# A change to a kernel

A Trainium2 kernel in raw Bass. Each change is traced through the code before it is run; then its result is given, and at the end why.

## The inputs

From the reference program:

~~~python
D_MODEL = 1024
BATCH = 1
SEQ = 512
DEPTH = 1
DEC_BATCH = 1
DEC_SEQ = 64
PAST_LEN = 1024
CHUNK = 64
Q_BLOCK = 128
FOX_HEADS = D_MODEL // 128
FOX_DH = 64
DIFF_HEADS = D_MODEL // 256
DIFF_DH = 64
FOX_W = FOX_HEADS * FOX_DH
DIFF_W = DIFF_HEADS * 2 * DIFF_DH
MIX_W = FOX_W + DIFF_W
IN_W = 3 * FOX_W + FOX_HEADS + 3 * DIFF_W
REL_BUCKETS = 32
REL_MAX_DIST = 128
PEER_HEADS = 8
PEER_KEYS = 128
PEER_EXPERTS = PEER_KEYS * PEER_KEYS
PEER_QDIM = 256
PEER_TOPK = 16
PEER_BLOCK = 128
LN_EPS = 1e-5
NEG_INF = -1e30
DEEP_ALPHA = (2 * DEPTH) ** 0.25
DEEP_BETA = (8 * DEPTH) ** -0.25
kernel_name = "hybrid_fox_diffattn_peer_stream_step"
_drawn_inputs = setup_inputs
def setup_inputs(seed: int = 0) -> dict:
    key = jax.random.key(seed)
    ks = jax.random.split(key, 32)
    f32 = jnp.float32
    nrm = lambda k, shape, s=1.0: jax.random.normal(k, shape, f32) * s
    col_scale = jnp.concatenate([
        jnp.ones((2 * FOX_W,), f32), jnp.full((FOX_W,), DEEP_BETA, f32),
        jnp.ones((FOX_HEADS + 2 * DIFF_W,), f32), jnp.full((DIFF_W,), DEEP_BETA, f32)])
    return {
        "x_prompt": nrm(ks[0], (BATCH, SEQ, D_MODEL)),
        "x_sample": nrm(ks[1], (DEC_BATCH, DEC_SEQ, D_MODEL)),
        "cache_fox_k": nrm(ks[2], (DEPTH, DEC_BATCH, PAST_LEN, FOX_HEADS, FOX_DH)),
        "cache_fox_v": nrm(ks[3], (DEPTH, DEC_BATCH, PAST_LEN, FOX_HEADS, FOX_DH), DEEP_BETA),
        "cache_fox_logf": jax.nn.log_sigmoid(jax.random.uniform(ks[4], (DEPTH, DEC_BATCH, PAST_LEN, FOX_HEADS), f32, 1.0, 5.0)),
        "cache_diff_k": nrm(ks[5], (DEPTH, DEC_BATCH, PAST_LEN, DIFF_HEADS, 2 * DIFF_DH)),
        "cache_diff_v": nrm(ks[6], (DEPTH, DEC_BATCH, PAST_LEN, DIFF_HEADS, 2 * DIFF_DH), DEEP_BETA),
        "w_in": nrm(ks[7], (DEPTH, D_MODEL, IN_W), D_MODEL ** -0.5) * col_scale,
        "b_f": jax.random.uniform(ks[8], (DEPTH, FOX_HEADS), f32, 1.0, 4.0),
        "lam_q1": nrm(ks[9], (DEPTH, DIFF_DH), 0.1),
        "lam_k1": nrm(ks[10], (DEPTH, DIFF_DH), 0.1),
        "lam_q2": nrm(ks[11], (DEPTH, DIFF_DH), 0.1),
        "lam_k2": nrm(ks[12], (DEPTH, DIFF_DH), 0.1),
        "subln_g": 1.0 + nrm(ks[13], (DEPTH, 2 * DIFF_DH), 0.02),
        "w_out": nrm(ks[14], (DEPTH, MIX_W, D_MODEL), MIX_W ** -0.5 * DEEP_BETA),
        "rel_bias": nrm(ks[15], (REL_BUCKETS, DIFF_HEADS), 0.5),
        "ln1_g": 1.0 + nrm(ks[16], (DEPTH, D_MODEL), 0.02),
        "ln1_b": nrm(ks[17], (DEPTH, D_MODEL), 0.02),
        "ln2_g": 1.0 + nrm(ks[18], (DEPTH, D_MODEL), 0.02),
        "ln2_b": nrm(ks[19], (DEPTH, D_MODEL), 0.02),
        "peer_wq": nrm(ks[20], (DEPTH, D_MODEL, PEER_HEADS * PEER_QDIM), D_MODEL ** -0.5),
        "peer_subkeys": nrm(ks[21], (DEPTH, PEER_HEADS, 2, PEER_KEYS, PEER_QDIM // 2), (PEER_QDIM // 2) ** -0.5),
        "peer_u": nrm(ks[22], (DEPTH, PEER_EXPERTS, D_MODEL), D_MODEL ** -0.5),
        "peer_v": nrm(ks[23], (DEPTH, PEER_EXPERTS, D_MODEL), DEEP_BETA),
    }
def setup_inputs(seed=0):
    import zlib
    import numpy as np
    out = dict(_drawn_inputs(seed))
    spreads = {}
    factors = {'cache_fox_logf': 12.473,
     'lam_q1': 3.017,
     'lam_k1': 4.803,
     'subln_g': 2.709,
     'ln2_g': 8.337,
     'ln2_b': 8.215,
     'cache_fox_k': 2.668}
    for name, (base, spread) in spreads.items():
        noise = np.random.default_rng([zlib.crc32(name.encode()), seed]).standard_normal(out[name].shape)
        drawn = base * np.exp(spread * noise) if base else spread * noise
        out[name] = __import__('jax').numpy.asarray(drawn.astype(out[name].dtype))
    for name, factor in factors.items():
        out[name] = (out[name] * factor).astype(out[name].dtype)
    return out
~~~

## The kernel

This version passes the check below. Parts that the changes do not touch are left out, as marked.

~~~python
from contextlib import ExitStack
import math
import numpy as np
import concourse.bass as bass
from concourse import mybir
ALU = mybir.AluOpType
ACT = mybir.ActivationFunctionType
AX = mybir.AxisListType
F32 = mybir.dt.float32
U32 = mybir.dt.uint32
P = 128
D = 1024
KT = D // P
SEQ, DEC, PAST = 512, 64, 1024
NBP = SEQ // P
NB = NBP + 1
FOX_HEADS, DH = 8, 64
GROUPS = 8
MATS = 2 * GROUPS
SKEYS = PAST + P
QSCALE = DH ** -0.5
MASKED = -1e30 / QSCALE
HEADS, NKEYS, TOPK = 8, 128, 16
HALVES = 2 * HEADS
CAND = TOPK * TOPK
SLOTS = HEADS * TOPK
NEG_MAX = -3.0e38
EPS = 1e-5
ALPHA = 2.0 ** 0.25
LAM_INIT = 0.8 - 0.6 * math.exp(-0.3 * 0)
BUCKETS, MAX_DIST = 32, 128
REACH = PAST + P
FLEN = REACH + SEQ
TPL = 2 * SEQ - P
PROMPT_PART = (REACH - (SEQ - P) - (P - 1), TPL + P - 1, P)
SAMPLE_PART = (P - (DEC - 1), PAST + DEC + DEC - 1, DEC)
SETUP_ROWS = 4
FCH = FLEN // SETUP_ROWS
SMP = NBP
LAST = NB - 1
WRING = 5
HELD = 4
X_STEPS, O_STEPS, W_STEPS = 13, 14, HEADS + 2
H_STEPS, O0_STEPS = 6, 9
def parts_of(p):
    return ((0, 1), (1, 3), (3, 8)) if p == 0 else ((0, 4), (4, 8)) if p == SMP else ((0, 8),)
def t_plan(p):
    plan, ends = [], {h1 - 1: n for n, (_, h1) in enumerate(parts_of(p))}
    rounds = [(r if r < HEADS else None, r - 1 if r else None) for r in range(HEADS + 1)]
    if p == 0:
        rounds = [(0, None), (None, 0), (1, None)] + rounds[2:]
    for r in rounds:
        plan += [("round", r, s) for s in range(4)]
        if r[1] in ends:
            plan += [("decode", ends[r[1]], s) for s in range(5)]
    return plan
def t0_marks():
    out = []
    for steps, lo, hi in ((4, -27.3, -27.0), (4, -26.9, -26.5), (5, -25.2, -24.8), (4, -24.5, -22.0), (4, -21.0, 2.0),
                          (4, 4.0, 7.0), (5, 7.0, 10.0), (25, 10.0, 38.0)):
        out += [lo + (k + 0.5) * (hi - lo) / steps for k in range(steps)]
    return out
PART_BASE = [sum(len(parts_of(q)) for q in range(p)) for p in range(NB + 1)]
def part_at(p, at):
    if p == SMP:
        return PART_BASE[NB]
    return PART_BASE[p] + 1 + next(n for n, (_, h1) in enumerate(parts_of(p)) if at < h1 * TOPK)
PART_STARTS = {(p, h0 * TOPK if p < SMP else 0) for p in range(NB) for h0, _ in parts_of(p)}
URING, VRING = 6, 6
U_MORE, V_MORE = ((368, 1), (438, 2)), ((360, 3), (430, 3))
D_MORE = ((432, 8),)
GRP = 4
MARKS = 16
DRING = 8
JSLOTS = NBP * SLOTS + DEC
U_LAG, H_LAG = 3, 2
D_LAG = U_LAG + H_LAG + GRP - 1
V_LAG = D_LAG + 3
V_AT = V_LAG - U_LAG
J_STEPS = JSLOTS + V_LAG
def part_of(k):
    return min(k // SLOTS, NBP)
def on_tensor(k):
    p = part_of(k)
    at = k - p * SLOTS
    if p == SMP:
        return True
    if at < 3:
        return False
    if 350 <= k < 380:
        return k % 2 == 0
    lo, hi = (52, 116) if p == SMP - 1 else (62, 122)
    return lo <= at < hi or k % 3 != 2
X_PSUM = 440
PE_COUNT = [0]
for _k in range(JSLOTS):
    PE_COUNT.append(PE_COUNT[-1] + on_tensor(_k))
def ring_plan(count, first, more):
    order, had, last, plan, n = list(range(first)), {}, {}, [], first
    more = dict(more)
    for k in range(count):
        if k in more:
            order = list(range(n, n + more[k])) + order
            n += more[k]
        b = order.pop(0)
        order.append(b)
        plan.append((b, last.get(b), had.get(b, 0)))
        last[b], had[b] = k, had.get(b, 0) + 1
    return plan
U_PLAN = ring_plan(JSLOTS, URING, U_MORE)
V_PLAN = ring_plan(JSLOTS, VRING, V_MORE)
D_PLAN = ring_plan(PE_COUNT[JSLOTS], DRING, [(PE_COUNT[k], n) for k, n in D_MORE])
U_BUFS, V_BUFS = (first + sum(n for _, n in more) for first, more in ((URING, U_MORE), (VRING, V_MORE)))
def nkeys(p):
    return PAST + DEC if p == SMP else (p + 1) * P
def rounds_of(p):
    t = -(-nkeys(p) // P)
    return [(c, min(4, t - c)) for c in range(0, t, 4)]
def mats(p):
    return GROUPS if p == SMP else MATS
def a_steps(p):
    return 3 * (GROUPS - 1) + 10 if p == SMP else MATS + 5
def a_end(p):
    return MATS * p + mats(p)
BAND = 32
BIAS_ROW = SEQ + P - 1
T_ROUNDS = [mats(p) * len(rounds_of(p)) for p in range(NB)]
BLOCK_1 = (5, 26), (26, 54), (54, 65), (65, 81), (70, 122)
BLOCKS = (-30, 6), (6, 46), (46, 60), (60, 78), (66, 121)
def mid_slots(p):
    x, a = (BLOCK_1 if p == 1 else BLOCKS)[0:2]
    return range((p - 1) * SLOTS + x[1], (p - 1) * SLOTS + a[1] - 4)
MID_OF = {k: p for p in range(1, SMP) for k in mid_slots(p)}
T_BASE = [sum(T_ROUNDS[:p]) for p in range(NB + 1)]
def spans():
    out = [("j", 0, J_STEPS, 0.0, float(J_STEPS))]
    for p in range(NB):
        if p == 0:
            x, a, o, w, t = (-100.0, -72.0), (-79.2, -45.0), (-45.0, -30.0), (-30.0, -20.0), (-27.3, 40.0)
            out.append(("h", 0, H_STEPS, -58.5, -46.0))
        elif p == SMP:
            x, a, o, w, t = (335.0, 361.0), (361.0, 403.0), (403.0, 417.0), (417.0, 433.0), (422.0, 488.0)
        else:
            x, a, o, w, t = ((p - 1) * SLOTS + np.array(BLOCK_1 if p == 1 else BLOCKS)).astype(float)
            out.append(("c", p, 1, x[1], x[1] + 1.0))
        out += [("x", p, X_STEPS) + tuple(x), ("a", p, a_steps(p)) + tuple(a), ("o", p, O_STEPS if p else O0_STEPS) + tuple(o),
                ("w", p, W_STEPS) + tuple(w), ("t", p, len(t_plan(p))) + tuple(t)]
        end = float(min((p + 1) * SLOTS, JSLOTS) + V_LAG)
        late = 4.0 if p == SMP - 1 else 0.0
        out.append(("f", p, 1, end + 1.0 + late, end + 2.0 + late))
        rows = 433.0 if p == SMP - 2 else end + 4.0 + late if p > SMP - 2 else (p + 1) * SLOTS + 78.0
        out.append(("n", p, 2, rows, rows + (3.0 if p in (1, SMP) else 10.0)))
    out.append(("c", 0, 2, 434.0, 446.0))
    return out
def weave(lanes):
    marks = []
    for name, p, steps, lo, hi in spans():
        marks += [(m, name, p) for m in (t0_marks() if (name, p) == ("t", 0) else
                                         [lo + (k + 0.5) * (hi - lo) / steps for k in range(steps)])]
    live = {}
    for _, name, p in sorted(marks):
        if name in lanes:
            if (name, p) not in live:
                live[name, p] = lanes[name](p)
            next(live[name, p])
    for lane in live.values():
        assert next(lane, None) is None
EARLY = 14
EARLY_AT = {("wo", 4): 6, ("wo", 5): 1, ("wo", 6): 1, ("wo", 7): 1, ("wq", 0): 1, ("wq", 1): 1, ("wq", 2): 1, ("wq", 3): 1, ("wq", 4): 1}
def x_tiles(p):
    return [("qk", i) for i in range(EARLY if p == 1 else 0, MATS)] + [("wv", i) for i in range(HELD, 8)]
def y_tiles(p):
    att = []
    if p == SMP:
        for g in range(GROUPS):
            att += [("ck", g), ("cv", g)]
    return att + [("wo", i) for i in range(KT)] + [("wq", i) for i in range(HALVES)]
STREAM = [(p,) + t for p in range(NB) for t in x_tiles(p) + y_tiles(p)]
WHERE = {t: n for n, t in enumerate(STREAM)}
def build(nc, a, o, scr):
    with ExitStack() as ctx:
        def sb(name, shape, dt=F32):
            return ctx.enter_context(nc.sbuf_tensor(name, shape, dt))
        def sem(name):
            return ctx.enter_context(nc.semaphore(name))
# ... lines 186 to 213 left out
        NK = PAST + DEC
        logit_s = [kv[:, n * NK:(n + 1) * NK] for n in range(2)]
        pT_s = [kv[:, 2 * NK + n * SKEYS:2 * NK + (n + 1) * SKEYS].rearrange("p (c q) -> p c q", q=P) for n in range(2)]
        late = 2 * NK + 2 * SKEYS
# ... lines 218 to 273 left out
        acc = ctx.enter_context(nc.psum_tensor("acc", [P, D], F32))
        mixer = ctx.enter_context(nc.psum_tensor("mixer", [P, 6 * 512], F32))
# ... lines 276 to 376 left out
        def wait(eng, semaphore, value):
            if value > 0:
                eng.wait_ge(semaphore, value)
        class Chain:
            def __init__(self, eng, semaphore):
                self.eng, self.sem, self.n = eng, semaphore, 0
            def link(self, ins):
                self.n += 1
                ins.then_inc(self.sem, 1)
                self.eng.wait_ge(self.sem, self.n)
        def slot(p, kind, i):
            return wring[:, WHERE[(p, kind, i)] % WRING, :]
        def landed(pe, p, kind, i):
            if p == 1 and kind == "qk" and i < EARLY:
                pe.wait_ge(early_in[i], 16)
                return early[i]
            n = WHERE[(p, kind, i)]
            pe.wait_ge(w_in[n % WRING], 16 * (n // WRING + 1))
            return wring[:, n % WRING, :]
        def on_scalar(m):
            return m < FOX_HEADS or m % 2 == 0
        def head_out(eng, p, m):
            if p == SMP:
                eng.wait_ge(oA_out, 12 * SMP + m + 1)
            elif on_scalar(m):
                eng.wait_ge(oA_out, 12 * p + (m + 1 if m < FOX_HEADS else FOX_HEADS + (m - FOX_HEADS) // 2 + 1))
            else:
                eng.wait_ge(oD_out, 4 * p + (m - FOX_HEADS) // 2 + 1)
        def row_added(eng, k):
            if on_tensor(k):
                eng.wait_ge(vP_used, PE_COUNT[k + 1])
            else:
                eng.wait_ge(vD_used, k + 1 - PE_COUNT[k + 1])
        def keys_gone(eng):
            eng.wait_ge(o_done, MATS * SMP)
            eng.wait_ge(out_k, 16 * SMP)
            eng.wait_ge(out_v, 16 * SMP)
        def load(sp, p, kind, i):
            n = WHERE[(p, kind, i)]
            if n >= WRING:
                p0, kind0, i0 = STREAM[n - WRING]
                semaphore, value = {
                    "qk": (qk_done, MATS * p0 + i0 + 1),
                    "wv": (v_done, 8 * p0 + i0 + 1),
                    "ck": (s_done, MATS * p0 + i0 + 1),
                    "cv": (o_done, MATS * p0 + i0 + 1),
# ... lines 423 to 425 left out
                sp.wait_ge(semaphore, value)
            src = {"qk": "w_qk", "wv": "w_v", "wo": "w_out", "wq": "w_pq", "ck": "c_k", "cv": "c_v"}[kind]
            sp.dma_start(wring[:, n % WRING, :], a[src][i]).then_inc(w_in[n % WRING], 16)
        def x_sync(sp, p):
            wait(sp, wo_done, KT * p)
            sp.dma_start(xT[:, :, :].rearrange("p c q -> p (c q)"), a["xT"][p * P:(p + 1) * P, :]).then_inc(xT_in, 16)
            if p == SMP:
                sp.wait_ge(s_done, MATS * SMP)
                sp.dma_start(d_neg[96:96 + FOX_HEADS, 0:PAST], a["c_logf"]).then_inc(lf_in, 16)
            for kind, i in x_tiles(p):
                load(sp, p, kind, i)
                if p == 0 and (kind, i) == ("qk", 0):
                    sp.dma_start(wg[:, :, :].rearrange("p c n -> p (c n)"), a["w_g"]).then_inc(s_const, 16)
                    sp.dma_start(gbias[:, :], a["b_f"]).then_inc(s_const, 16)
                if p == 0 and (kind, i) == ("qk", 2):
                    sp.dma_start(onehot_r, a["onehot"]).then_inc(s_rel, 16)
                    sp.dma_start(relb, a["rel"]).then_inc(s_rel, 16)
                    sp.dma_start(lam_v[:, :, :].rearrange("p c n -> p (c n)"), a["lam"]).then_inc(s_lamin, 16)
                if p >= 3 and (kind, i) == ("qk", 7):
                    y_store(sp, p - 3)
                if p == 0 and (kind, i) in (("qk", 4), ("qk", 6), ("qk", 8), ("qk", 10)):
                    t = i // 2 - 2
                    sp.dma_start(held[:, t, :], a["w_v"][t]).then_inc(held_in, 16)
        def sample_bias(sp, h):
            if h >= 2:
                sp.wait_ge(max_done, MATS * SMP + FOX_HEADS // 2 + h - 1)
            _, n_, copies = SAMPLE_PART
            src = bass.AP(scr["srows"].tensor, h * copies * (n_ + 1) + copies - 1, [[n_, DEC], [1, PAST + DEC]])
            for r in (0, DEC):
                sp.dma_start(bias_s[1 + h % 2][r:r + DEC, 0:PAST + DEC], src).then_inc(sbias_in[h % 2], 16)
        def stores(sp, p):
# ... lines 457 to 469 left out
        def y_sync(sp, p):
# ... lines 471 to 478 left out
            ahead = 0
            for n, (kind, i) in enumerate(y_tiles(p)):
                load(sp, p, kind, i)
                for t in range(ahead, ahead + (EARLY_AT.get((kind, i), 0) if p == 0 else 0)):
                    if t == 2:
                        sp.wait_ge(s_row, SETUP_ROWS)
# ... lines 485 to 487 left out
                    ahead += 1
                if (kind, i) == ("wo", 3):
                    stores(sp, p)
                if (kind, i) in (("cv", 5), ("cv", 6)):
                    sample_bias(sp, i - 3)
        def y_store(sp, p):
            frames = DEC if p == SMP else P
            sp.wait_ge(y_done, p + 1)
            sp.dma_start(o["y"][p * P:p * P + frames, :], y_acc[p % 2][0:frames, :]).then_inc(out_y[p % 2], 16)
        def norm_row(pe, row, banks):
            for hf, bank in enumerate(banks):
                last = pe.matmul(bank, ident[64:96, 64 + row:65 + row].broadcast_to([32, P]),
                                 d_neg[64:96, hf * 512:(hf + 1) * 512], start=True, stop=True)
            return last
        def wide_row(pe, row, hf, bank):
            return pe.matmul(bank, ident[:, 64 + row:65 + row].broadcast_to([P, P]), d_neg[:, hf * 512:(hf + 1) * 512],
                             start=True, stop=True)
        def keep_warm(pe, n):
            for _ in range(n):
                pe.matmul(ps_t[:, :], ident[:, :], d_neg[:, 0:512], start=True, stop=True)
        def bias_rows(pe, rows):
            pe.wait_ge(s_rel, 32)
            for c in rows:
                wait(pe, s_rowc, c - 1)
                pe.matmul(ps_s[0:4, c % 2 * 512:c % 2 * 512 + FCH], relb, onehot_r[:, c * FCH:(c + 1) * FCH], start=True, stop=True)\
                    .then_inc(s_row, 1)
        def x_tensor(pe, p):
            frames = DEC if p == SMP else P
            pe.wait_ge(xT_in, 16 * (p + 1))
            wait(pe, qh_out, HEADS * p)
            wait(pe, t_out, T_BASE[p])
            wait(pe, y_done, p - 2)
# ... lines 520 to 552 left out
        def turned(p, n):
            return ps_o[:, 0, :] if p == SMP and n % 2 else ps_t[:, :]
        def head_sums(p, m, width):
            return ps_o[:, 1 if p else m % 2, 0:width]
        def ready(pe, p):
            pe.wait_ge(q_out, 4 * (p + 1))
            pe.wait_ge(k_out, 2 * (p + 1))
            pe.wait_ge(d_done, p + 1)
            if p == 0:
                pe.wait_ge(s_pad, 1)
                pe.wait_ge(s_made, 6)
                pe.wait_ge(ln_in, 16)
            wait(pe, sc_out, HEADS * p)
        def a_tensor(pe, p):
            nk, tb = nkeys(p), T_BASE[p]
# ... lines 568 to 580 left out
            def transposes(m):
                if not 0 <= m < MATS:
                    return
                pe.wait_ge(exp_done, MATS * p + m + 1)
                wait(pe, t_out, tb + m)
                for j in range(nk // P):
                    last = pe.transpose(turned(p, m)[:, j * P:(j + 1) * P], logit_p[m % 3][:, j * P:(j + 1) * P], ident[:, :])
                last.then_inc(t_done, 1)
# ... lines 589 to 663 left out
        def h_tensor(pe, _):
            pe.wait_ge(oA_out, FOX_HEADS)
            for c in range(4):
                last = pe.transpose(ps_s[:, D + c * P:D + (c + 1) * P], x1[0][:, c * P:(c + 1) * P], ident[:, :])
            last.then_inc(mixF_done, 1)
            yield
            yield
            pe.wait_ge(mixF_out, 1)
            for c in range(4):
                wo_tile(pe, 0, c, mixT0, acc_p)
                yield
        def wo_tile(pe, p, c, mix, sums):
            w = landed(pe, p, "wo", c)
            for hf in range(2):
                last = pe.matmul(sums[hf], mix[:, c, :], w[:, hf * 512:(hf + 1) * 512], start=c == 0, stop=c == KT - 1)
            last.then_inc(wo_done, 1)
            if c == 0:
                for k in range(KT):
                    pe.matmul(sums[k // 4][:, k % 4 * P:(k % 4 + 1) * P], xT[:, k, :], ident_a[:, :], start=False, stop=False)
# ... lines 683 to 722 left out
        def o_tensor(pe, p):
# ... lines 724 to 728 left out
            for c in range(KT):
                last = pe.transpose(ps_s[:, c * P:c * P + frames], x1[p % 3][0:frames, c * P:(c + 1) * P], ident[0:frames, 0:frames])
            last.then_inc(mixT_done, 1)
            yield
            yield
            head_out(pe, p, mats(p) - 2)
            head_out(pe, p, mats(p) - 1)
            if p < SMP:
                pe.wait_ge(u_used, mid_slots(p).stop)
            pe.wait_ge(mixT_out, p + 1)
            for c in range(KT):
                wo_tile(pe, p, c, mixT, [ps_o[:, hf, :] for hf in range(2)])
                if c == 3:
                    yield
            norm_row(pe, 0, [ps_s[:, 0:512], ps_s[:, 512:D]]).then_inc(ln1_row, 1)
            for _ in range(4):
                yield
            pe.wait_ge(attn_read, p)
            norm_row(pe, 1, [ps_o[:, hf, :] for hf in range(2)]).then_inc(ln1_row, 1)
            yield
            yield
            pe.wait_ge(x1_done, p + 1)
            for c in range(KT):
                last = pe.transpose(ps_s[:, c * P:(c + 1) * P], x1[p % 3][:, c * P:(c + 1) * P], ident[:, :])
            last.then_inc(x1T_done, 1)
            yield
            yield
        def w_tensor(pe, p):
            def key_scores(h):
                pe.wait_ge(qh_out, HEADS * p + h + 1)
                if h >= 2:
                    pe.wait_ge(sc_out, HEADS * p + h - 1)
                for j in range(2):
                    last = pe.matmul(ps_s[:, h % 2 * 512 + j * P:h % 2 * 512 + (j + 1) * P], qh[h % 2][:, j * P:(j + 1) * P],
                                     sub_k[:, 2 * h + j, :], start=True, stop=True)
                last.then_inc(sc_done, 1)
            if p == 0:
                pe.wait_ge(s_subk, 16)
            pe.wait_ge(x1T_out, p + 1)
            for t in range(W_STEPS):
                if t < HEADS:
                    if t >= 2:
                        pe.wait_ge(qh_out, HEADS * p + t - 1)
                    for j in range(2):
                        if (p, t, j) == (0, 1, 1):
# ... lines 774 to 778 left out
                        last.then_inc(qh_done, 1)
                if 0 <= t - 1 < HEADS and (p, t) != (0, 1):
                    key_scores(t - 1)
                yield
        def j_tensor(pe, _):
            for j in range(J_STEPS):
                v = j - V_LAG
                if v >= 0 and on_tensor(v):
                    p, n = part_of(v), PE_COUNT[v]
                    first = n == PE_COUNT[p * SLOTS]
                    last_one = PE_COUNT[v + 1] == PE_COUNT[min((p + 1) * SLOTS, JSLOTS)]
                    sums = acc_s if p == SMP else acc_p
                    if first and p == SMP:
                        pe.wait_ge(y_done, SMP - 1)
                    elif first:
# ... lines 794 to 802 left out
        def n_tensor(pe, p):
            pe.wait_ge(sc_out, HEADS * min(p + 3, NB))
            pe.wait_ge(t_out, T_BASE[min(p + 3, NB)])
            wait(pe, y_done, p)
            if p >= SMP - 1:
                pe.wait_ge(u_used, SMP * SLOTS)
                pe.wait_ge(acc_read, SMP)
                norm_row(pe, 2, [ps_o[:, hf, :] for hf in range(2)])
# ... lines 811 to 845 left out
        def mixed_free(act, p):
            if p >= 3:
                act.wait_ge(u_used, (p - 2) * SLOTS)
                act.wait_ge(acc_made, p - 2)
        def a_scalar(act, p):
            nk, tb = nkeys(p), T_BASE[p]
            mixed = x1[p % 3]
            def exps(m):
                if not 0 <= m < MATS:
                    return
                act.wait_ge(max_done, MATS * p + m + 1)
                rows = logit_p[m % 3][:, 0:nk]
                nc.scalar.activation(rows, rows, ACT.Exp, scale=-1.0, bias=neg_max[:, m:m + 1], accum_out=row_sum[:, m:m + 1])\
                    .then_inc(exp_done, 1)
            def move_pT(m):
                if not 0 <= m < MATS:
                    return
                if m >= 2:
                    act.wait_ge(o_done, MATS * p + m - 1)
                act.wait_ge(t_done, tb + m + 1)
                nc.scalar.copy(pT2[m % 2][:, 0:nk // P, :], turned(p, m)[:, 0:nk].rearrange("p (c q) -> p c q", q=P)).then_inc(t_out, 1)
            def output(m):
                if not (0 <= m < MATS and on_scalar(m)):
                    return
                if m == 0:
                    mixed_free(act, p)
                width = DH if m < FOX_HEADS else P
                col = m * DH if m < FOX_HEADS else m // 2 * P
                act.wait_ge(inv_done, MATS * p + m + 1)
                act.wait_ge(o_done, MATS * p + m + 1)
                nc.scalar.activation(mixed[:, col:col + width], head_sums(p, m, width), ACT.Copy,
                                     scale=row_inv[:, m:m + 1]).then_inc(oA_out, 1)
# ... lines 878 to 882 left out
        def sample_scalar(act, p):
# ... lines 884 to 886 left out
            def exps(g_):
                if not 0 <= g_ < GROUPS:
                    return
                act.wait_ge(max_done, MATS * p + g_ + 1)
                rows = logit_s[g_ % 2][:, 0:nk]
                nc.scalar.activation(rows, rows, ACT.Exp, scale=-1.0, bias=neg_max[:, g_:g_ + 1], accum_out=row_sum[:, g_:g_ + 1])\
                    .then_inc(exp_done, 1)
            def move_pT(g_, r):
                if not 0 <= g_ < GROUPS:
                    return
                c0, n = rounds[r]
                keys = min(P, nk - c0 * P)
                if g_ >= 2 and r == 0:
                    act.wait_ge(o_done, MATS * p + g_ - 1)
                act.wait_ge(t_done, tb + nr * g_ + r + 1)
                nc.scalar.copy(pT_s[g_ % 2][0:keys, c0:c0 + n, :],
                               turned(p, nr * g_ + r)[0:keys, 0:n * P].rearrange("p (c q) -> p c q", q=P)).then_inc(t_out, 1)
            def output(g_):
# ... lines 905 to 912 left out
                first = mixed[0:DEC, g_ * P:g_ * P + width]
                other = mixed[0:DEC, g_ * P + DH:(g_ + 1) * P] if fox else second[:, at:at + P]
                nc.scalar.activation(first, ps_o[0:DEC, 1, 0:width], ACT.Copy, scale=row_inv[0:DEC, g_:g_ + 1])
                nc.scalar.activation(other, ps_o[DEC:P, 1, P - width:P], ACT.Copy, scale=row_inv[DEC:P, g_:g_ + 1]).then_inc(oA_out, 1)
# ... lines 917 to 925 left out
        def h_scalar(act, _):
            for t in range(H_STEPS):
                if t == 1:
                    act.wait_ge(mixF_done, 1)
                    nc.scalar.copy(mixT0[:, 0:4, :], ps_s[:, D:D + 512].rearrange("p (c q) -> p c q", q=P)).then_inc(mixF_out, 1)
                yield
# ... lines 932 to 954 left out
        def o_scalar(act, p):
            frames = DEC if p == SMP else P
            for t in range(O_STEPS):
                if t == 1:
                    act.wait_ge(rms_v, p + 1)
                    nc.scalar.activation(ms4[0:frames, 1, :], ms4[0:frames, 0, :], ACT.Sqrt, scale=1.0 / P, bias=eps[0:frames, 0:1])\
                        .then_inc(rms_r, 1)
                if t == 4:
                    act.wait_ge(mixT_done, p + 1)
                    act.wait_ge(o_done, a_end(p))
                    for q in range(0, P, frames):
                        last = nc.scalar.copy(mixT[:, :, q:q + frames],
                                              ps_s[:, 0:D].rearrange("p (c q) -> p c q", q=P)[:, :, 0:frames])
                    last.then_inc(mixT_out, 1)
                if t == 8:
                    act.wait_ge(ln_v, p + 1)
                    nc.scalar.activation(rstd[:, 0:1], mv[:, 1:2], ACT.Sqrt, bias=eps[:, 0:1]).then_inc(ln_r, 1)
                if t == 13:
                    act.wait_ge(x1T_done, p + 1)
                    act.wait_ge(wo_done, KT * (p + 1))
                    nc.scalar.copy(mixT[:, :, :], ps_s[:, 0:D].rearrange("p (c q) -> p c q", q=P)).then_inc(x1T_out, 1)
                yield
        def w_scalar(act, p):
            def query(h):
                if 0 <= h < HEADS:
                    act.wait_ge(qh_done, HALVES * p + 2 * h + 2)
                    if h >= 2:
                        act.wait_ge(sc_done, HEADS * p + h - 1)
                    nc.scalar.copy(qh[h % 2][:, 0:2 * P], ps_o[:, h % 2, 0:2 * P]).then_inc(qh_out, 1)
            def score(h):
                if 0 <= h < HEADS:
                    act.wait_ge(sc_done, HEADS * p + h + 1)
                    if h == 0:
                        wait(act, pick_done, PART_BASE[p])
                    nc.scalar.copy(sc_flat[:, h * 2 * P:(h + 1) * 2 * P], ps_s[:, h % 2 * 512:h % 2 * 512 + 2 * P]).then_inc(sc_out, 1)
            for t in range(W_STEPS):
                if (p, t) == (0, 2):
                    score(0)
# ... lines 993 to 996 left out
        def t_scalar(act, p):
            for kind, n, s in t_plan(p):
                if (kind, s) == ("decode", 0):
                    act.wait_ge(top_done, PART_BASE[p] + n + 1)
                    h0, h1 = parts_of(p)[n]
                    nc.scalar.activation(g_next[:, h0 * TOPK:h1 * TOPK], best_v[:, h0:h1, :].rearrange("p h k -> p (h k)"),
                                         ACT.Exp).then_inc(gexp_done, 1)
                yield
        def j_scalar(act, _):
            for j in range(J_STEPS):
                k = j - U_LAG - H_LAG
                if 0 <= k < JSLOTS and k % GRP == GRP - 1:
                    s = k - GRP + 1
                    p, c = part_of(k), s % MARKS
                    at = s - p * SLOTS
                    act.wait_ge(u_used, k + 1)
                    if s >= MARKS:
                        act.wait_ge(coef_done, (k - MARKS) // GRP + 1)
                    nc.scalar.activation(act_h[:, c:c + GRP], hid[:, c:c + GRP], ACT.Gelu).then_inc(gelu_done, 1)
                    if (p, at) in PART_STARTS:
                        act.wait_ge(pick_done, part_at(p, at))
                    if s >= MARKS:
                        wait(act, diag_done, PE_COUNT[k - MARKS + 1])
                        wait(act, vD_used, k - MARKS + 1 - PE_COUNT[k - MARKS + 1])
                    act.wait_ge(gelu_done, k // GRP + 1)
                    for i in range(GRP):
                        last = nc.scalar.activation(coef[:, c + i:c + i + 1], act_h[:, c + i:c + i + 1], ACT.Copy,
                                                    scale=g[p % 2][:, at + i:at + i + 1])
                    last.then_inc(coef_done, 1)
                    act.wait_ge(coef_done, k // GRP + 1)
# ... lines 1027 to 1046 left out
        def f_scalar(act, p):
            act.wait_ge(ln2_v, p + 1)
            nc.scalar.activation(rstd2[:, p % 2, 0:1], mv2[:, p % 2, 1:2], ACT.Sqrt, bias=eps[:, 0:1]).then_inc(ln2_r, 1)
            yield
        def c_scalar(act, p):
            if p:
# ... lines 1053 to 1058 left out
                return
            act.wait_ge(qh_out, HEADS * NB)
            act.wait_ge(x1_done, NB)
            for hf in range(2):
                nc.scalar.copy(ps_o[:, hf, :], x1[(SMP - 1) % 3][:, hf * 512:(hf + 1) * 512]).then_inc(x_copied, 1)
            yield
            act.wait_ge(sc_out, HEADS * NB)
            act.wait_ge(y_done, SMP - 1)
            for hf in range(2):
                nc.scalar.copy(ps_s[:, hf * 512:(hf + 1) * 512], x1[SMP % 3][:, hf * 512:(hf + 1) * 512]).then_inc(x_copied, 1)
            yield
        def x_vector(dve, p, chain):
# ... lines 1071 to 1073 left out
            for t in range(X_STEPS):
                if t == 1:
# ... lines 1076 to 1082 left out
                    link(nc.vector.tensor_scalar(na, z, -1.0, None, ALU.mult))
                    nc.vector.tensor_tensor(na, na, z, ALU.min).then_inc(gate_z, 1)
                if t == 3:
                    dve.wait_ge(gate_e, p + 1)
# ... lines 1087 to 1094 left out
                if t == 7:
                    link(nc.vector.tensor_tensor(l, l, t5, ALU.mult))
                    link(nc.vector.tensor_tensor(l, l, na, ALU.add))
                    link(nc.vector.tensor_tensor(l, l, e, ALU.mult))
                    nc.vector.scalar_tensor_tensor(lf_row, z, 0.0, l, ALU.min, ALU.subtract).then_inc(logf_done, 1)
                if t == 9:
                    dve.wait_ge(logf_done, p + 1)
# ... lines 1102 to 1126 left out
        def a_vector(dve, p, chain):
            nk, tb, link = nkeys(p), T_BASE[p], chain.link
            mixed = x1[p % 3]
            def logits(m):
# ... lines 1131 to 1134 left out
                if m == 0:
                    wait(dve, sc_done, HEADS * p)
                    if p == 0:
                        dve.wait_ge(s_tmask, 2)
# ... lines 1139 to 1147 left out
            def inverse(m):
                if not 0 <= m < MATS:
                    return
                dve.wait_ge(exp_done, MATS * p + m + 1)
                last = nc.vector.reciprocal(row_inv[:, m:m + 1], row_sum[:, m:m + 1])
                if not on_scalar(m):
                    link(last)
                    last = nc.vector.tensor_scalar(row_inv[:, m:m + 1], row_inv[:, m:m + 1], lam_s[:, 5:6], None, ALU.mult)
                last.then_inc(inv_done, 1)
            def merge(m):
                if not 0 <= m < MATS or on_scalar(m):
                    return
                dst = mixed[:, m // 2 * P:(m // 2 + 1) * P]
                dve.wait_ge(inv_done, MATS * p + m + 1)
                dve.wait_ge(o_done, MATS * p + m + 1)
                head_out(dve, p, m - 1)
                nc.vector.scalar_tensor_tensor(dst, head_sums(p, m, P), row_inv[:, m:m + 1], dst, ALU.mult, ALU.add)\
                    .then_inc(oD_out, 1)
# ... lines 1166 to 1185 left out
            def inverse(g_):
                if not 0 <= g_ < GROUPS:
                    return
                dve.wait_ge(exp_done, MATS * p + g_ + 1)
                last = nc.vector.reciprocal(row_inv[:, g_:g_ + 1], row_sum[:, g_:g_ + 1])
                if g_ >= FOX_HEADS // 2:
                    link(last)
                    last = nc.vector.tensor_scalar(row_inv[DEC:P, g_:g_ + 1], row_inv[DEC:P, g_:g_ + 1], lam_s[DEC:P, 5:6], None, ALU.mult)
                last.then_inc(inv_done, 1)
# ... lines 1195 to 1240 left out
        def o_vector(dve, p, chain):
# ... lines 1242 to 1244 left out
            for t in range(O_STEPS):
# ... lines 1246 to 1249 left out
                        link(nc.vector.tensor_tensor(df, df, second, ALU.add))
                    else:
                        dve.wait_ge(oD_out, 4 * (p + 1))
                        dve.wait_ge(oA_out, 12 * (p + 1))
                    link(nc.vector.tensor_tensor(y_sq[r, :], df, df, ALU.mult))
                    nc.vector.tensor_reduce(ms4[r, 0, :], y_sq[r, :].rearrange("p (h n) -> p h n", h=4), AX.X, ALU.add).then_inc(rms_v, 1)
                if t == 2:
                    dve.wait_ge(rms_r, p + 1)
                    link(nc.vector.reciprocal(ms4[r, 2, :], ms4[r, 1, :]))
                    d4 = mixed[r, 512:D].rearrange("p (h n) -> p h n", h=4)
                    link(nc.vector.tensor_tensor(d4, d4, ms4[r, 2, :].unsqueeze(2).broadcast_to([frames, 4, P]), ALU.mult))
                    nc.vector.tensor_tensor(d4, d4, subln[r, :].unsqueeze(1).broadcast_to([frames, 4, P]), ALU.mult).then_inc(mix_done, 1)
                if t == 7:
                    dve.wait_ge(wo_done, KT * (p + 1))
                    for hf in range(2):
                        last = nc.vector.bn_stats(stats[:, hf, :], ps_o[:, hf, :])
                    link(last)
                    nc.vector.bn_aggr(mv[:, :], stats[:, :, :].rearrange("p a n -> p (a n)")).then_inc(ln_v, 1)
                if t == 9:
                    dve.wait_ge(ln_r, p + 1)
                    link(nc.vector.reciprocal(rstd[:, 1:2], rstd[:, 0:1]))
                    nc.vector.tensor_scalar(mixed[:, :], ps_o2, mv[:, 0:1], rstd[:, 1:2], ALU.subtract, ALU.mult).then_inc(attn_read, 1)
                    dve.wait_ge(attn_read, p)
                    dve.wait_ge(ln1_row, 2 * p + 1)
                    link(nc.vector.tensor_tensor(mixed[:, :], mixed[:, :], ps_s[:, 0:D], ALU.mult))
                if t == 11:
                    dve.wait_ge(ln1_row, 2 * p + 2)
                    nc.vector.tensor_tensor(mixed[:, :], mixed[:, :], ps_o2, ALU.add).then_inc(x1_done, 1)
                yield
        def t_vector(dve, p, chain):
            link = chain.link
            tv = top_v[:, :, :].rearrange("p (h a) k -> p h a k", a=2)
            ti = top_i[:, :, :].rearrange("p (h a) k -> p h a k", a=2)
            c3 = cand[:, :].rearrange("p (i j) -> p i j", j=TOPK)
            g3 = g_next[:, :].rearrange("p (h k) -> p h k", k=TOPK)
            flat = best_i[:, :, :].rearrange("p h k -> p (h k)")
            def last_eight(h):
                return nc.vector.max_index(best_i[:, h, 8:16], best_v[:, h, 8:16], cand2[:, :])
            def search(heads, s):
                r, h = heads
                halves = (2 * r, 2 * r + 1) if r is not None else ()
                if s == 0:
                    for n in halves:
                        dve.wait_ge(sc_out, HEADS * p + r + 1)
                        last = nc.vector.max(top_v[:, n, 0:8], sc[:, n, :])
                    if h is not None:
                        if h and all(h1 != h for _, h1 in parts_of(p)):
                            last_eight(h - 1)
                        last = nc.vector.tensor_tensor(c3, tv[:, h, 0, :].unsqueeze(2).broadcast_to([P, TOPK, TOPK]),
# ... lines 1299 to 1327 left out
                def same(half):
                    link(nc.vector.tensor_tensor(oh3, pick[:, half, cols].unsqueeze(2).broadcast_to([P, nh * TOPK, TOPK]),
                                                 iota16[:, :].unsqueeze(1).broadcast_to([P, nh * TOPK, TOPK]), ALU.is_equal))
                def number(half):
                    link(nc.vector.tensor_tensor(oh4, oh4, ti[:, h0:h1, half, :].unsqueeze(2).broadcast_to([P, nh, TOPK, TOPK]),
                                                 ALU.mult))
# ... lines 1334 to 1399 left out
        def f_vector(dve, p, chain):
            link, y, n = chain.link, y_acc[p % 2], p % 2
            end = min((p + 1) * SLOTS, JSLOTS)
            dve.wait_ge(vP_used, PE_COUNT[end])
            wait(dve, vD_used, end - PE_COUNT[end])
            if p == SMP:
                dve.wait_ge(acc_made, NB)
# ... lines 1407 to 1418 left out
        def n_vector(dve, p, chain):
            link, y, n = chain.link, y_acc[p % 2], p % 2
            dve.wait_ge(ln2_r, p + 1)
            link(nc.vector.reciprocal(rstd2[:, n, 1:2], rstd2[:, n, 0:1]))
            link(nc.vector.tensor_scalar(y[:, :], y[:, :], mv2[:, n, 0:1], rstd2[:, n, 1:2], ALU.subtract, ALU.mult))
            yield
            dve.wait_ge(ln2_row, p + 1)
            link(nc.vector.tensor_tensor(y[:, :], y[:, :], ps_o2 if p >= SMP - 1 else ps_s[:, 0:D], ALU.mult))
            bs = acc_p if p >= SMP - 1 else acc_s
            link(nc.vector.tensor_tensor(y[:, 0:512], y[:, 0:512], bs[0], ALU.add))
            nc.vector.tensor_tensor(y[:, 512:D], y[:, 512:D], bs[1], ALU.add).then_inc(y_done, 1)
            yield
        def gather(pool, table, k):
# ... lines 1432 to 1434 left out
            if table == "peer_u":
                if (p, at) in PART_STARTS:
                    pool.wait_ge(idx_done, part_at(p, at))
                buf, landed_, own = u_buf[b], u_in[b], b < URING
                if before is not None:
# ... lines 1440 to 1451 left out
            pool.indirect_dma_start(buf, None, a[table],
                                    bass.IndirectOffsetOnAxis(ap=idx[p % 2][:, at:at + 1], axis=0)).then_inc(landed_, 16)
        block = ctx.enter_context(nc.Block())
        @block.sync
# ... lines 1456 to 1504 left out
            def copies(first, n, copies_, name, h, signal):
                dst = bass.AP(scr[name].tensor, h * copies_ * (n + 1), [[n + 1, copies_], [1, n]])
                src = bass.AP(scr["row"].tensor, h * FLEN + first, [[0, copies_], [1, n]])
                pool.dma_start(dst, src).then_inc(signal, 16)
# ... lines 1509 to 1530 left out
        def _(pe):
            weave({"x": lambda p: x_tensor(pe, p), "a": lambda p: sample_tensor(pe, p) if p == SMP else a_tensor(pe, p), "h": lambda p: h_tensor(pe, p), "o": lambda p: o_tensor(pe, p) if p else o0_tensor(pe), "w": lambda p: w_tensor(pe, p), "j": lambda p: j_tensor(pe, p),
                   "n": lambda p: n_tensor(pe, p)})
        @block.scalar
        def _(act):
            for c in range(SETUP_ROWS):
                act.wait_ge(s_row, c + 1)
                nc.scalar.mul(row_stage[:, c * FCH:(c + 1) * FCH], ps_s[0:4, c % 2 * 512:c % 2 * 512 + FCH], 1.0 / QSCALE)\
                    .then_inc(s_rowc, 1)
            act.wait_ge(s_lam, 1)
            act.wait_ge(s_made, 1)
            nc.scalar.activation(lam_s[:, 2:4], lam_s[:, 0:2], ACT.Exp).then_inc(s_lame, 1)
            weave({"x": lambda p: x_scalar(act, p), "a": lambda p: sample_scalar(act, p) if p == SMP else a_scalar(act, p), "h": lambda p: h_scalar(act, p), "o": lambda p: o_scalar(act, p) if p else o0_scalar(act), "w": lambda p: w_scalar(act, p), "t": lambda p: t_scalar(act, p),
                   "j": lambda p: j_scalar(act, p), "f": lambda p: f_scalar(act, p), "c": lambda p: c_scalar(act, p)})
# ... lines 1545 to 1560 left out
            def o_lane(p):
                if p == 0:
                    dve.wait_ge(s_subln, 16)
                    chain.link(nc.vector.tensor_scalar(subln[:, :], subln[:, :], 1.0 - LAM_INIT, None, ALU.mult))
                return o_vector(dve, p, chain) if p else o0_vector(dve, chain)
            weave({"x": lambda p: x_vector(dve, p, chain), "a": lambda p: sample_vector(dve, p, chain) if p == SMP else a_vector(dve, p, chain), "o": o_lane, "t": lambda p: t_vector(dve, p, chain),
                   "j": lambda p: j_vector(dve, p), "f": lambda p: f_vector(dve, p, chain), "n": lambda p: n_vector(dve, p, chain)})
def _bucket(rel):
    half, exact = BUCKETS // 2, BUCKETS // 4
    n = abs(rel)
    steps = sum(n ** (half - exact) >= exact ** (half - exact) * (MAX_DIST // exact) ** k for k in range(1, half - exact))
    return (half if rel > 0 else 0) + (n if n < exact else exact + steps)
def kernel(**inputs):
# ... lines 1574 to 1576 left out
    def blocks(v):
        s = v[1]
        return np.concatenate([v[0].reshape(NBP, P, D), np.concatenate([s, s])[None]])
    def tiled(w):
        k, n = w.shape
        return w.reshape(k // P, P, n // P, P).transpose(2, 1, 0, 3).reshape(n // P, P, -1)
# ... lines 1583 to 1611 left out
    ins = {k: nc.dram_tensor(f"in_{k}", v.shape, mybir.dt.from_np(v.dtype), kind="ExternalInput").ap()
           for k, v in arrays.items()}
    o = {k: nc.dram_tensor(f"out_{k}", s, F32, kind="ExternalOutput").ap() for k, s in outs.items()}
    scr = {k: nc.dram_tensor(f"scr_{k}", s, F32, kind="Internal").ap()
# ... lines 1616 to 1623 left out
    for rows, t in ((slice(0, SEQ), SEQ), (slice(SEQ, SEQ + DEC), DEC)):
# ... lines 1625 to 1628 left out
~~~

## The check

Each version is built for the chip and then run in the instruction-level simulator with its race detector on. The run must end, and the outputs must be finite and agree with the reference within bounds. A version can fail by a data race, a semaphore race, a deadlock, NaN or inf, wrong values, a read of memory that it has not written, or a refusal by the build. The simulator fills memory that was never written with NaN and refuses most reads of bytes that still belong to an earlier tile.

## Change 1, to the kernel above

~~~diff
--- before.py
+++ after.py
@@ -40,7 +40,7 @@
 LAST = NB - 1
 WRING = 5
 HELD = 4
-X_STEPS, O_STEPS, W_STEPS = 13, 14, HEADS + 2
+X_STEPS, O_STEPS, W_STEPS = 13, 21, HEADS + 2
 H_STEPS, O0_STEPS = 6, 9
 def parts_of(p):
     return ((0, 1), (1, 3), (3, 8)) if p == 0 else ((0, 4), (4, 8)) if p == SMP else ((0, 8),)
@@ -67,8 +67,8 @@
     return PART_BASE[p] + 1 + next(n for n, (_, h1) in enumerate(parts_of(p)) if at < h1 * TOPK)
 PART_STARTS = {(p, h0 * TOPK if p < SMP else 0) for p in range(NB) for h0, _ in parts_of(p)}
 URING, VRING = 6, 6
-U_MORE, V_MORE = ((368, 1), (438, 2)), ((360, 3), (430, 3))
-D_MORE = ((432, 8),)
+U_MORE, V_MORE = ((368, 1), (441, 2)), ((360, 3), (433, 3))
+D_MORE = ((435, 8),)
 GRP = 4
 MARKS = 16
 DRING = 8
@@ -80,6 +80,7 @@
 J_STEPS = JSLOTS + V_LAG
 def part_of(k):
     return min(k // SLOTS, NBP)
+OUT_ROWS = 42, 34
 def on_tensor(k):
     p = part_of(k)
     at = k - p * SLOTS
@@ -87,11 +88,11 @@
         return True
     if at < 3:
         return False
-    if 350 <= k < 380:
+    if 350 <= k < 380 or OUT_ROWS[min(p, 1)] <= at < OUT_ROWS[min(p, 1)] + 18 and p < SMP - 1 or 392 <= k < 412:
         return k % 2 == 0
     lo, hi = (52, 116) if p == SMP - 1 else (62, 122)
     return lo <= at < hi or k % 3 != 2
-X_PSUM = 440
+X_PSUM = 443
 PE_COUNT = [0]
 for _k in range(JSLOTS):
     PE_COUNT.append(PE_COUNT[-1] + on_tensor(_k))
@@ -125,8 +126,8 @@
 BAND = 32
 BIAS_ROW = SEQ + P - 1
 T_ROUNDS = [mats(p) * len(rounds_of(p)) for p in range(NB)]
-BLOCK_1 = (5, 26), (26, 54), (54, 65), (65, 81), (70, 122)
-BLOCKS = (-30, 6), (6, 46), (46, 60), (60, 78), (66, 121)
+BLOCK_1 = (5, 26), (26, 52), (52, 67), (67, 83), (72, 122)
+BLOCKS = (-30, 5), (5, 44), (44, 62), (62, 79), (67.5, 121)
 def mid_slots(p):
     x, a = (BLOCK_1 if p == 1 else BLOCKS)[0:2]
     return range((p - 1) * SLOTS + x[1], (p - 1) * SLOTS + a[1] - 4)
@@ -139,7 +140,7 @@
             x, a, o, w, t = (-100.0, -72.0), (-79.2, -45.0), (-45.0, -30.0), (-30.0, -20.0), (-27.3, 40.0)
             out.append(("h", 0, H_STEPS, -58.5, -46.0))
         elif p == SMP:
-            x, a, o, w, t = (335.0, 361.0), (361.0, 403.0), (403.0, 417.0), (417.0, 433.0), (422.0, 488.0)
+            x, a, o, w, t = (338.0, 361.0), (361.0, 402.0), (402.0, 420.0), (420.0, 436.0), (425.0, 488.0)
         else:
             x, a, o, w, t = ((p - 1) * SLOTS + np.array(BLOCK_1 if p == 1 else BLOCKS)).astype(float)
             out.append(("c", p, 1, x[1], x[1] + 1.0))
@@ -148,9 +149,9 @@
         end = float(min((p + 1) * SLOTS, JSLOTS) + V_LAG)
         late = 4.0 if p == SMP - 1 else 0.0
         out.append(("f", p, 1, end + 1.0 + late, end + 2.0 + late))
-        rows = 433.0 if p == SMP - 2 else end + 4.0 + late if p > SMP - 2 else (p + 1) * SLOTS + 78.0
+        rows = 436.0 if p == SMP - 2 else end + 4.0 + late if p > SMP - 2 else (p + 1) * SLOTS + 79.5
         out.append(("n", p, 2, rows, rows + (3.0 if p in (1, SMP) else 10.0)))
-    out.append(("c", 0, 2, 434.0, 446.0))
+    out.append(("c", 0, 2, 437.0, 449.0))
     return out
 def weave(lanes):
     marks = []
@@ -441,7 +442,7 @@
                     sp.dma_start(onehot_r, a["onehot"]).then_inc(s_rel, 16)
                     sp.dma_start(relb, a["rel"]).then_inc(s_rel, 16)
                     sp.dma_start(lam_v[:, :, :].rearrange("p c n -> p (c n)"), a["lam"]).then_inc(s_lamin, 16)
-                if p >= 3 and (kind, i) == ("qk", 7):
+                if (p, kind, i) in ((3, "qk", 7), (SMP, "wv", 3)):
                     y_store(sp, p - 3)
                 if p == 0 and (kind, i) in (("qk", 4), ("qk", 6), ("qk", 8), ("qk", 10)):
                     t = i // 2 - 2
@@ -738,10 +739,10 @@
             pe.wait_ge(mixT_out, p + 1)
             for c in range(KT):
                 wo_tile(pe, p, c, mixT, [ps_o[:, hf, :] for hf in range(2)])
-                if c == 3:
+                if c < KT - 1:
                     yield
             norm_row(pe, 0, [ps_s[:, 0:512], ps_s[:, 512:D]]).then_inc(ln1_row, 1)
-            for _ in range(4):
+            for _ in range(5):
                 yield
             pe.wait_ge(attn_read, p)
             norm_row(pe, 1, [ps_o[:, hf, :] for hf in range(2)]).then_inc(ln1_row, 1)
@@ -966,10 +967,10 @@
                         last = nc.scalar.copy(mixT[:, :, q:q + frames],
                                               ps_s[:, 0:D].rearrange("p (c q) -> p c q", q=P)[:, :, 0:frames])
                     last.then_inc(mixT_out, 1)
-                if t == 8:
+                if t == 15:
                     act.wait_ge(ln_v, p + 1)
                     nc.scalar.activation(rstd[:, 0:1], mv[:, 1:2], ACT.Sqrt, bias=eps[:, 0:1]).then_inc(ln_r, 1)
-                if t == 13:
+                if t == 20:
                     act.wait_ge(x1T_done, p + 1)
                     act.wait_ge(wo_done, KT * (p + 1))
                     nc.scalar.copy(mixT[:, :, :], ps_s[:, 0:D].rearrange("p (c q) -> p c q", q=P)).then_inc(x1T_out, 1)
@@ -1259,20 +1260,20 @@
                     d4 = mixed[r, 512:D].rearrange("p (h n) -> p h n", h=4)
                     link(nc.vector.tensor_tensor(d4, d4, ms4[r, 2, :].unsqueeze(2).broadcast_to([frames, 4, P]), ALU.mult))
                     nc.vector.tensor_tensor(d4, d4, subln[r, :].unsqueeze(1).broadcast_to([frames, 4, P]), ALU.mult).then_inc(mix_done, 1)
-                if t == 7:
+                if t == 14:
                     dve.wait_ge(wo_done, KT * (p + 1))
                     for hf in range(2):
                         last = nc.vector.bn_stats(stats[:, hf, :], ps_o[:, hf, :])
                     link(last)
                     nc.vector.bn_aggr(mv[:, :], stats[:, :, :].rearrange("p a n -> p (a n)")).then_inc(ln_v, 1)
-                if t == 9:
+                if t == 16:
                     dve.wait_ge(ln_r, p + 1)
                     link(nc.vector.reciprocal(rstd[:, 1:2], rstd[:, 0:1]))
                     nc.vector.tensor_scalar(mixed[:, :], ps_o2, mv[:, 0:1], rstd[:, 1:2], ALU.subtract, ALU.mult).then_inc(attn_read, 1)
                     dve.wait_ge(attn_read, p)
                     dve.wait_ge(ln1_row, 2 * p + 1)
                     link(nc.vector.tensor_tensor(mixed[:, :], mixed[:, :], ps_s[:, 0:D], ALU.mult))
-                if t == 11:
+                if t == 18:
                     dve.wait_ge(ln1_row, 2 * p + 2)
                     nc.vector.tensor_tensor(mixed[:, :], mixed[:, :], ps_o2, ALU.add).then_inc(x1_done, 1)
                 yield
~~~

### Trace

1. Hunks in order.
- `O_STEPS` 14 to 21: lane "o" of blocks 1 to 4 on three engines.
- `U_MORE`, `V_MORE`, `D_MORE`: late ring buffers join 3 slots later (441, 433, 435).
- `OUT_ROWS` added.
- `on_tensor`: more rows go to the half-and-half split, altering `PE_COUNT`, `D_PLAN`, `vP_used` and `vD_used` targets.
- `X_PSUM` 440 to 443: where the row source moves to `ps_o`.
- `BLOCK_1`, `BLOCKS`: lane windows; `mid_slots` follows.
- Spans of SMP, of lane "n" and of lane "c" 0: shifted.
- `x_sync`: the `y_store` trigger changes; touches `y_acc`, `out_y`, `o["y"]`.
- `o_tensor`: yields between `wo_tile` calls, and 5 yields after `norm_row` 0.
- `o_scalar`: 8 to 15, 13 to 20. `o_vector`: 7, 9, 11 to 14, 16, 18.

2. Does `o_tensor` still yield `O_STEPS` times? `weave` calls `next` once per mark and then asserts `next(lane, None) is None`. The old printed yields are 2 + 1 + 4 + 2 + 2 = 11, so the left-out head must hold 3 for 14. The new ones are 2 + 7 (`c` = 0..6) + 5 + 2 + 2 = 18, and with 3 that is 21. The count agrees with `O_STEPS`.

3. Are the three "o" lanes in a workable order? Tensor: step 3 does the mix transposes, step 5 tile 0, step 6 tile 1, ..., step 11 tile 6, step 12 tile 7 and `norm_row` 0, step 17 `norm_row` 1, step 19 the x1 transposes.
Scalar: step 4 copies `mixT`, 15 takes the root, 20 copies x1T. Vector: 14 statistics, 16 scaling, 18 the add with `x1_done`.
The chain is `wo_done` (12), `ln_v` (14), `ln_r` (15), `attn_read` (16), row 1 (17), `x1_done` (18), `x1T_done` (19), `x1T_out` (20). Each consumer step is later than its producer step. `norm_row` 0 writes `ps_s` at step 12 after `mixT_out`, which marks the scalar read of `ps_s` complete. That closes the order.

4. Can another tensor lane write `ps_o` or `ps_s` between the now separated `wo_tile` calls? Block 2 has o = 128 + (44, 62) = (172, 190), a = (133, 172), w = (190, 207). Lane n(0) begins at 256 - 128 + 79.5 = 207.5. Block 3 has x = (226, 261), a = (261, 300), o = (300, 318), w = (318, 335), and n(1) is (335.5, 338.5). Block 4 has x = (338, 361), a up to 402, o up to 420, w up to 436, and n(2) is (436, 446).
Only lane "j" runs inside an "o" window, and its printed destinations are `acc_s` or `acc_p`. The left-out lines 794 to 802 hold the rest of it. No printed lane intrudes.

5. Does x of SMP meet n(1)? n(1) has marks 336.25 and 337.75; x of SMP has its first at 338 + 0.5*23/13 = 338.88. `x_tensor` waits `y_done` >= 2, which n_vector(1) supplies at 337.75. In order on the vector engine.
Lane "c" 0 has marks 440 and 446. n_vector(2) has marks 438.5 and 443.5, so its `y_done` (3) comes before the `ps_s` copy at 446. `X_PSUM` = 443 moves with it by 3, as the copy into `ps_o` does (437 to 440).

6. `on_tensor` changes: `at` in 42..59 for block 0, 34..51 for blocks 1 and 2, and k in 392..411 for block 3. `row_added`, `f_vector` and `j_scalar` all take totals from `PE_COUNT`, which is rebuilt from the same function. `at < 3` still returns False first. `D_PLAN` uses `PE_COUNT[435]`, consistent with `D_MORE`. The consumers in `j_vector` and `gather` are partly left out; nothing printed uses a stale number.

7. Now the store trigger. Old: `if p >= 3 and (kind, i) == ("qk", 7)`, giving `y_store(sp, 0)` at p = 3 and `y_store(sp, 1)` at p = 4. New: `if (p, kind, i) in ((3, "qk", 7), (SMP, "wv", 3))`. Does the loop ever produce ("wv", 3)?
It runs over `x_tiles(p)` = `[("qk", i) for i in range(EARLY if p == 1 else 0, MATS)] + [("wv", i) for i in range(HELD, 8)]` with `HELD = 4`. For p = 4 the pairs are qk 0..15, then wv 4, 5, 6, 7. Tiles wv 0 to 3 are held in `held` and never streamed. So ("wv", 3) never occurs, and `y_store(sp, 1)` is never called from here.

8. Is the p = 3 trigger alive? qk 7 is in range(0, 16), so `y_store(sp, 0)` runs: it waits `y_done` >= 1 and adds 16 to `out_y[0]`. For p = 4 nothing is stored.
Could another printed line store block 1? `y_store` is called in no other printed place. `y_sync`, `stores` and the sync block are partly left out, but they are unchanged and passed when block 1 was already stored by the old trigger; blocks 2, 3 and 4 are what remain for them.

9. What follows from the missing store? `y_store(p)` is `sp.dma_start(o["y"][p*P : ...], y_acc[p % 2]...).then_inc(out_y[p % 2], 16)`. Buffer `y_acc[1]` serves blocks 1 and 3. In the race-free old version block 3's first vector write of `y_acc[1]` had to be ordered after the store's read of block 1, and the completion signal of that DMA itself is `out_y[1]`. The Trainium skill's DMA page states that only the full increment of 16 says the transfer is complete. So some vector path of block 3 needs `out_y[1]` >= 16; the exact line sits in left-out `f_vector` or `j_vector` code.

10. With the store gone, who raises `out_y[1]` to 16? Only `y_store(3)`, and it begins with `sp.wait_ge(y_done, 4)`. `y_done` 4 comes from `n_vector(3)`, which follows block 3's writes into `y_acc[1]` on the same vector queue. The vector engine waits for `out_y[1]`, sync waits for `y_done` 4: a cycle. An end-of-kernel wait for 32 on `out_y[1]` would also receive only 16.

11. If no such wait existed, rows 128 to 255 of `o["y"]` would never be written and would come back as NaN. That is the fallback, but the reuse of `y_acc[1]` makes the wait likely in a version that passed the race detector.

12. Weighing: the lane timing, the step counts and the ring shifts close. The dead trigger ("wv", 3) is certain on every schedule. The first failure met is the stall of the vector engine at block 3's reuse of `y_acc[1]`, before any output can be compared. The forecast is a hang, with NaN in the output as the less likely form.

Verdict before the run: it deadlocks (chance of passing: 3 in 100).

### Result

The version deadlocked.

~~~text
DeadlockException: Deadlock detected!
simulate(): machine quiescent with 15 timeline(s) still parked — deadlock:
  Core 0: PE waits for ACT, ACT waits for SP, SP waits for PE.
  Core 0: PE is stuck at I-9292 (Matmult, kernel.py:640): t_out (Sem162) is 84 and must be >= 85. ACT I-12753 (TensorCopy, kernel.py:903) would add 1, but comes 1 instruction after I-12751, where ACT is stuck; 3 more instructions would add to it.
  Core 0: ACT is stuck at I-12751 (Activation, kernel.py:1037): out_y1 (Sem233) is 0 and must be >= 16. SP I-583 (DMACopy, kernel.py:497) would add 16, but comes 26 instructions after I-531, where SP is stuck.
  Core 0: SP is stuck at I-531 (DMACopy, kernel.py:429): o_done (Sem163) is 70 and must be >= 71. PE I-9307 (Matmult, kernel.py:655) would add 1, but comes 13 instructions after I-9292, where PE is stuck; 1 more instruction would add to it.
  Core 0: DVE is 
~~~

## Trying a fix

Step 7 found the fault: the pair (SMP, "wv", 3) never streams, so ACT waits at 0 for 16 on out_y1, and SP at o_done 70. A streamed pair must trigger the store; "wv" 4 is the nearest later one, keeping the delay. The DVE line is cut.

~~~diff
--- before.py
+++ after.py
@@ -443,5 +443,5 @@
                     sp.dma_start(relb, a["rel"]).then_inc(s_rel, 16)
                     sp.dma_start(lam_v[:, :, :].rearrange("p c n -> p (c n)"), a["lam"]).then_inc(s_lamin, 16)
-                if (p, kind, i) in ((3, "qk", 7), (SMP, "wv", 3)):
+                if (p, kind, i) in ((3, "qk", 7), (SMP, "wv", 4)):
                     y_store(sp, p - 3)
                 if p == 0 and (kind, i) in (("qk", 4), ("qk", 6), ("qk", 8), ("qk", 10)):
~~~

SP reaches tile "wv" 4 before the attention tiles of SMP. Its load waits for qk 11 of that block, which follows x_tensor's own wait for y_done 2, so the store adds no cycle and out_y1 reaches 16 well before block 3 needs it. The remaining risk is a race or stall in the moved windows or the later ring buffers that the early deadlock hid; the step and mark arithmetic speaks against it. Chance of passing: 90 in 100.

The patched version passed the check.

The run confirms that the streamed pair cures the fault: block 1's store is issued again, at the first wv tile that block 4 streams. The version was not run on a chip. The patch brings back the store with its own wait for `y_done` 2, adds nothing else, and gives up no part of the change. The forecast's order through qk 11 rests partly on left-out lines of `x_tensor`. The moved windows and ring shifts passed together; no hunk was tested alone.

## Why change 1 failed

The rule comes from the code: `x_tiles(p)` streams wv tiles only from `HELD = 4` on, so a trigger for block 4 in the loop of `x_sync` must name one of those or a qk tile. Before the change, `p >= 3` with qk 7 matched a tile streamed in both blocks. A chip would hang too: the store of block 1 is absent from the program itself, the next increment of `out_y1` that the message names, SP I-583, comes after the instruction where SP is stuck, and the Trainium skill's page on debugging hangs lists unsatisfiable semaphore waits as a cause.

The trace in hindsight. The forecast was right. Step 7 decided it, with the dead ("wv", 3) trigger.
Step 9: "some vector path of block 3 needs `out_y[1]` >= 16" is false for the stall reported; the waiting engine is ACT, at an Activation. It rested on left-out lines. Its claim that "the exact line sits in left-out `f_vector` or `j_vector` code" is false for that stall too: line 1037 falls in the left-out end of `j_scalar`.
Step 10: "The vector engine waits for `out_y[1]`, sync waits for `y_done` 4: a cycle" is false for that stall; ACT waits for it, SP is stuck earlier, in `load`, and the cycle is PE, ACT, SP.
Step 12: "the stall of the vector engine at block 3's reuse" fails the same way.
The counts of step 2 (11 + 3 = 14, 18 + 3 = 21) stand on recount. The result settles that a wait on `out_y[1]` exists; the patched version, differing in one line, supports the closings of steps 3 to 6.

To carry over. When a trigger inside a loop is moved to another (kind, index) pair, list the pairs the loop really yields for that block, and if the new pair is missing, follow the semaphore that the dropped DMA would have raised to the engines that wait on it.
